# A change to a kernel

A Trainium2 kernel in Tile. Each change is traced through the code before it is run; then its result is given, and at the end why.

## The inputs

From the reference program:

~~~python
D_MODEL = 2048
BATCH = 1
SEQ = 512
DEPTH = 1
HEAD_DIM = 128
D_MIX = D_MODEL
FOX_HEADS = 8
NSA_HEADS = 8
NSA_KV_HEADS = 2
NSA_GROUP = NSA_HEADS // NSA_KV_HEADS
CMP_LEN = 32
CMP_STRIDE = 16
CMP_HIDDEN = 2 * HEAD_DIM
SLC_LEN = 64
SLC_TOPK = 16
WINDOW = 512
Q_BLOCK = 128
D_FF = ((8 * D_MODEL // 3 + 255) // 256) * 256
ROPE_THETA = 10000.0
NORM_EPS = 1e-6
MASK_VALUE = -1e30
SEL_BONUS = 1e6
D_IN = (3 * FOX_HEADS * HEAD_DIM + FOX_HEADS + NSA_HEADS * HEAD_DIM
        + 6 * NSA_KV_HEADS * HEAD_DIM + 3 * NSA_HEADS)
kernel_name = "hymba_fox_nsa_adaln_block"
_drawn_inputs = setup_inputs
def setup_inputs(seed: int = 0) -> dict:
    key = jax.random.key(seed)
    ks = jax.random.split(key, 24)
    f32 = jnp.float32
    nrm = lambda k, shape, s: jax.random.normal(k, shape, f32) * s
    L = DEPTH
    x = jax.random.normal(ks[0], (BATCH, SEQ, D_MODEL), f32)
    c = jax.random.normal(ks[1], (BATCH, D_MODEL), f32)
    offset = jax.random.randint(ks[2], (BATCH, 1), 0, 1024, dtype=jnp.int32)
    positions = offset + jnp.arange(SEQ, dtype=jnp.int32)[None, :]
    return {
        "x": x,
        "c": c,
        "positions": positions,
        "w_ada": nrm(ks[3], (L, D_MODEL, 6 * D_MODEL), 0.5 * D_MODEL ** -0.5),
        "b_ada": nrm(ks[4], (L, 6 * D_MODEL), 0.02),
        "norm_attn": 1.0 + nrm(ks[5], (L, D_MODEL), 0.02),
        "norm_ffn": 1.0 + nrm(ks[6], (L, D_MODEL), 0.02),
        "w_in": nrm(ks[7], (L, D_MODEL, D_IN), D_MODEL ** -0.5),
        "b_fgate": 2.0 + nrm(ks[8], (L, FOX_HEADS), 0.5),
        "cmp_pos": nrm(ks[9], (L, CMP_LEN, HEAD_DIM), 0.02),
        "w_kc1": nrm(ks[10], (L, CMP_LEN * HEAD_DIM, CMP_HIDDEN), (CMP_LEN * HEAD_DIM) ** -0.5),
        "w_kc2": nrm(ks[11], (L, CMP_HIDDEN, HEAD_DIM), CMP_HIDDEN ** -0.5),
        "w_vc1": nrm(ks[12], (L, CMP_LEN * HEAD_DIM, CMP_HIDDEN), (CMP_LEN * HEAD_DIM) ** -0.5),
        "w_vc2": nrm(ks[13], (L, CMP_HIDDEN, HEAD_DIM), CMP_HIDDEN ** -0.5),
        "beta_fox": 1.0 + nrm(ks[14], (L, FOX_HEADS * HEAD_DIM), 0.02),
        "beta_nsa": 1.0 + nrm(ks[15], (L, NSA_HEADS * HEAD_DIM), 0.02),
        "w_out": nrm(ks[16], (L, D_MIX, D_MODEL), D_MIX ** -0.5),
        "w_gate": nrm(ks[17], (L, D_MODEL, D_FF), D_MODEL ** -0.5),
        "w_up": nrm(ks[18], (L, D_MODEL, D_FF), D_MODEL ** -0.5),
        "w_down": nrm(ks[19], (L, D_FF, D_MODEL), D_FF ** -0.5),
        "final_norm": 1.0 + nrm(ks[20], (D_MODEL,), 0.02),
    }
def setup_inputs(seed=0):
    import zlib
    import numpy as np
    out = dict(_drawn_inputs(seed))
    spreads = {}
    factors = {'norm_attn': 8.0,
     'norm_ffn': 8.0,
     'cmp_pos': 8.0,
     'beta_fox': 8.0,
     'beta_nsa': 8.0,
     'final_norm': 2.878}
    for name, (base, spread) in spreads.items():
        noise = np.random.default_rng([zlib.crc32(name.encode()), seed]).standard_normal(out[name].shape)
        drawn = base * np.exp(spread * noise) if base else spread * noise
        out[name] = __import__('jax').numpy.asarray(drawn.astype(out[name].dtype))
    for name, factor in factors.items():
        out[name] = (out[name] * factor).astype(out[name].dtype)
    return out
~~~

## The kernel

This version passes the check below. Parts that the changes do not touch are left out, as marked.

~~~python
from contextlib import ExitStack
import numpy as np
import concourse.bass as bass
import concourse.tile as tile
from concourse import mybir
from concourse._compat import with_exitstack
F32 = mybir.dt.float32
F32R = mybir.dt.float32r
I32 = mybir.dt.int32
AF = mybir.ActivationFunctionType
OP = mybir.AluOpType
AX = mybir.AxisListType
P = 128
T = 512
NT = T // P
D = 2048
ND = D // P
DFF = 5632
HD = 128
FH = 8
# ... lines 21 to 27 left out
R_C, R_D, R_F, R_V = 1.0, 1.0, 1.0, 0.6
SCALE = HD ** -0.5
NCMP = 31
C_QF, C_KF, C_VF, C_FL = 0, 1024, 2048, 3072
# ... lines 32 to 58 left out
def _pi_parts():
    out, rest = [], TWO_PI
    for _ in range(3):
        e = 2.0 ** (np.floor(np.log2(rest)) - 7)
        v = np.floor(rest / e) * e
        out.append(float(v))
        rest -= v
    out.append(float(np.float32(rest)))
    return out
@with_exitstack
def hymba_block(ctx: ExitStack, tc: tile.TileContext, x, c, positions, w_ada, b_ada, norm_attn,
                norm_ffn, w_in, b_fgate, cmp_pos, w_kc1, w_kc2, w_vc1, w_vc2, beta_fox, beta_nsa,
                w_out, w_gate, w_up, w_down, final_norm, cst, out):
    nc = tc.nc
    x, out = x[0], out[0]
    w_ada, w_in, w_out = w_ada[0], w_in[0], w_out[0]
    w_gate, w_up, w_down = w_gate[0], w_up[0], w_down[0]
    w_kc1, w_kc2, w_vc1, w_vc2 = w_kc1[0], w_kc2[0], w_vc1[0], w_vc2[0]
    def pool(stack, name, bufs=1, **kw):
        return stack.enter_context(tc.tile_pool(name=name, bufs=bufs, **kw))
    con = pool(ctx, "con")
    aw = ExitStack()
    act = pool(aw, "act")
    wts = pool(aw, "wts")
    pk = ExitStack()
    ps = pool(pk, "ps", space=bass.MemoryType.PSUM)
    dram = pool(ctx, "dram", space=bass.MemoryType.DRAM)
    n_uid = [0]
    def uid(s):
        n_uid[0] += 1
        return f"{s}_{n_uid[0]}"
    SETS = {"mm": 4, "s": 3, "o": 1}
    BANKS_A = ["mm"] * 4
    BANKS_B = ["s", "s", "s", "o"]
    ctx.enter_context(tc.manual_schedule(engines={mybir.EngineType.SP}))
    def bank(tag, shape=(P, T)):
        return ps.tile(list(shape), F32, tag=tag, name=uid("ps" + tag), bufs=SETS[tag])
    def split_ap(t):
        return t.bitcast(F32)
# ... lines 98 to 101 left out
    md = ExitStack()
    mid = pool(md, "mid")
    st = ExitStack()
    early = pool(st, "early")
    st.enter_context(tc.manual_schedule())
    crow = early.tile([ND, P], F32, name="crow")
# ... lines 108 to 125 left out
    bfg = con.tile([P, FH], F32, name="bfg")
    nc.gpsimd.dma_start(bfg, b_fgate.to_broadcast([P, FH]))
    sl = con.tile([P, ND], F32, name="sl")
    se = con.tile([P, ND], F32, name="se")
    b = bank("o")
    nc.tensor.transpose(b[:, 0:ND], crow, ident[0:ND, 0:ND])
    crow = b[:, 0:ND]
    nc.scalar.activation(se, crow, AF.Exp, scale=-1.0)
# ... lines 134 to 148 left out
    def rows_of(r, tag, s):
        b = bank(tag)
        for t in range(NT):
            nc.tensor.matmul(b[:, t * P:(t + 1) * P], r[:, t:t + 1].to_broadcast([P, P]), ident,
                             start=True, stop=True)
        nc.scalar.copy(s, b)
        return s
    ssq = con.tile([P, NT], F32, name="ssq")
    ssq4 = early.tile([P, NT, 4], F32, name="ssq4")
    xT = early.tile([P, ND, T], F32, name="xT")
    tags = BANKS_A + BANKS_B
    for t in range(NT):
        for g in range(4):
            src = xtok[t, g // 2][:, g % 2, :]
            b = bank(tags[(t * 4 + g) % 8], (P, 4, P))
# ... lines 164 to 176 left out
    b = bank("s")
    nc.tensor.transpose(b[:, 0:P], rows1, ident)
    nc.vector.tensor_copy(vec[:, 0:P], b[:, 0:P])
    b = bank("s")
# ... lines 181 to 184 left out
    beta = vec[:, 128:144]
    fin = vec[:, 144:160]
    posT = vec[:, 160:192]
    rstd1 = rows_of(rstd_of(ssq, D, "rs1"), "mm", early.tile([P, T], F32, name="rstd1"))
    mod = con.tile([P, 96], F32, name="mod")
    spare, n_split = [], [0]
    def load_w(parts, ct, nk=2, extra=None, src=None, width=T, bufs=3):
        return fetch_w(parts, ct, nk, extra, src, width, bufs)()
    def fetch_w(parts, ct, nk=2, extra=None, src=None, width=T, bufs=3):
        pl = src or wts
        wr = pl.tile([P, nk, width], F32, tag="wr", name=uid("wr"), bufs=bufs)
        w = 0
        for part, n in parts:
            nc.sync.dma_start(wr[:, :, w:w + n], part(ct * nk * P, nk))
            w += n
        held = []
        def high():
# ... lines 202 to 206 left out
                wh = pl.tile([P, nk, width], F32R, tag="wh", name=uid("wh"), bufs=2)
                wl = pl.tile([P, nk, width], F32R, tag="wl", name=uid("wl"), bufs=2)
            todo = [(slice(0, w), wr[:, :, 0:w])]
            if extra is not None:
                e = extra[:, ct * nk:(ct + 1) * nk, :]
                todo.append((slice(w, w + e.shape[2]), e))
            held.extend((wh, wl, todo))
# ... lines 214 to 217 left out
        def low(sc, v):
            nc.vector.tensor_tensor(held[1][:, :, sc], v, split_ap(held[0])[:, :, sc], op=OP.subtract)
# ... lines 220 to 227 left out
        def high_now():
            early_high.append(1)
# ... lines 230 to 232 left out
    def cols(wd, c0, n):
        def f(r0, nk):
            return wd[r0:r0 + nk * P, c0:c0 + n].rearrange("(k p) n -> p k n", p=P)
        return (f, n)
    def cols2(wd, c0, step, cnt, n):
        return [cols(wd, c0 + i * step, n) for i in range(cnt)]
    def mm_ws(dst, wh, wl, k, w0, ah, al, first, last):
        w = slice(w0, w0 + P)
        nc.tensor.matmul(dst, wh[:, k, w], ah, start=first, stop=False)
        nc.tensor.matmul(dst, wh[:, k, w], al, start=False, stop=False)
        nc.tensor.matmul(dst, wl[:, k, w], ah, start=False, stop=last)
    def mm_as(dst, wh, wl, ah, al, first, last, **kw):
        nc.tensor.matmul(dst, ah, wh, start=first, stop=False, **kw)
        nc.tensor.matmul(dst, al, wh, start=False, stop=False, **kw)
        nc.tensor.matmul(dst, ah, wl, start=False, stop=last, **kw)
    def gemm(parts, a, nchunk, outs, extra=None, order=None, n_ada=0, n_cmp=0, n_att=0, k0=0, k1=None,
             hook=None, start=0, first=()):
        order = list(range(nchunk)) if order is None else order
# ... lines 251 to 257 stand in the diff
                for k in range(2):
                    i = ct * 2 + k
                    piece(wh, wl, k, a[order[i]], i == start, i == nchunk - 1)
                if 2 * n + 2 in (len(pieces) - len(pieces) % 2, 2 * len(pieces)):
                    att.run(n_att)
            if hook is not None:
                hook(ct)
    def ahead(parts, ct=0, extra=None):
        w = load_w(parts, ct, extra=extra)
        return [lambda: w]
    def bank_pieces(out):
        kind, w0, n, b = out
        def ws(wh, wl, k, ahl, first, last):
            mm_ws(b, wh, wl, k, w0, *ahl, first, last)
        def tok(t):
            ts = slice(t * P, (t + 1) * P)
            def f(wh, wl, k, ahl, first, last):
                ah, al = ahl[0][:, ts], ahl[1][:, ts]
                if kind == "as":
                    mm_as(b[t][:, 0:n], wh[:, k, w0:w0 + n], wl[:, k, w0:w0 + n], ah, al, first, last)
                else:
                    pick = [v[:, k, 0:3 * P].rearrange("p (a b) -> p a b", b=P)[:, 0::2, :]
                            if kind == "as02" else v[:, k, w0:w0 + n] for v in (wh, wl)]
                    mm_as(b[t // 2][:, t % 2, :], pick[0], pick[1], ah, al,
                          first and t % 2 == 0, last, skip_group_check=True)
            return f
        return [ws] if kind == "ws" else [tok(t) for t in range(NT)]
    class Attention:
        def __init__(self):
            self.queue, self.wait, self.pv, self.credit = [], [], None, 0.0
        def step(self):
            if self.pv is not None:
# ... lines 290 to 295 left out
            if self.queue:
                it = self.queue.pop(0)
                it[0]()
                self.wait.append(it)
# ... lines 300 to 311 left out
    side_ada, side_cmp = [], []
    def pump(side, n):
        while n and side:
            try:
                next(side[0])
                n -= 1
            except StopIteration:
                side.pop(0)
    def ada_block(pl, sec, j, width=512, nj=2):
        acc = pl.tile([P, width], F32, tag="acc", name=uid("acc"), bufs=1)
        c0 = sec * D + j * width
        src = w_ada[:, c0:c0 + width].rearrange("(q p) n -> p q n", p=P)
        n = width // P
        for q0 in range(0, ND, nj):
            wr = wts.tile([P, nj, width], F32, tag="wr", name=uid("ad"), bufs=3)
            nc.sync.dma_start(wr, src[:, q0:q0 + nj, :])
            for q in range(nj):
                s = sl[:, q0 + q:q0 + q + 1]
                if q0 + q == 0:
                    nc.vector.tensor_scalar(acc, wr[:, q, :], s, None, op0=OP.mult)
                else:
                    nc.vector.scalar_tensor_tensor(acc, wr[:, q, :], s, acc, op0=OP.mult, op1=OP.add)
            yield
        b = bank("s")
        for i in range(n):
            nc.tensor.matmul(b[:, i:i + 1], acc[:, i * P:(i + 1) * P], one_col, start=True, stop=True,
                             skip_group_check=True)
        m0 = sec * ND + j * n
        nc.vector.tensor_tensor(mod[:, m0:m0 + n], b[:, 0:n], b_mod[:, m0:m0 + n], op=OP.add)
    a_vec = con.tile([P, 2, ND], F32, name="a_vec")
    def scale_vec(which, i0, n):
        s0 = (1 if which == 0 else 4) * ND + i0
        nv = n_attn if which == 0 else n_ffn
        nc.vector.scalar_tensor_tensor(a_vec[:, which, i0:i0 + n], mod[:, s0:s0 + n], 1.0,
                                       nv[:, i0:i0 + n], op0=OP.add, op1=OP.mult)
    def act_tile(name, i):
        h = act.tile([P, T], F32R, tag="ah", name=uid(name + "h"), bufs=ND)
        l = act.tile([P, T], F32R, tag="al", name=uid(name + "l"), bufs=ND)
        return h, l
    def modulate(which, i, src, rb, pl):
        return modulate_b(*modulate_a(which, i, src, rb, pl))
    def modulate_a(which, i, src, rb, pl):
        sh = mod[:, (0 if which == 0 else 3) * ND + i:(0 if which == 0 else 3) * ND + i + 1]
        t = pl.tile([P, T], F32, tag="mt", name=uid("mt"), bufs=2)
        nc.vector.scalar_tensor_tensor(t, src, a_vec[:, which, i:i + 1], rb, op0=OP.mult, op1=OP.mult)
        h, l = act_tile("u", i)
        nc.scalar.activation(h, t, AF.Identity, bias=sh)
        return h, l, t, sh
    def modulate_b(h, l, t, sh):
        nc.vector.scalar_tensor_tensor(l, t, sh, split_ap(h), op0=OP.add, op1=OP.subtract)
        return h, l
    cosT = sinT = None
    def tables():
# ... lines 365 to 371 left out
        for dst, turn in ((sinT, 0.0), (cosT, 0.25)):
# ... lines 373 to 377 left out
            nc.vector.tensor_scalar(kk, kk, MAGIC, None, op0=OP.subtract)
# ... lines 379 to 391 left out
    S0 = [bank(t) for t in BANKS_B]
    S1 = [bank("mm") for _ in range(3)]
    p_qn = [cols(w_in, C_QN, 512)]
    p_cmp = [cols(w_in, C_KC, 512)]
    p_s1 = [cols(w_in, C_KS, 256), cols(w_in, C_KW, 128)]
    part = None
    u = []
    NJ = ND // 2
    HJ = NJ // 2
# ... lines 401 to 406 left out
    def unit(w, k, i, n, m, outs):
        return lambda: bank_pieces(("ws", m * P, P, outs[m]))[0](w[0], w[1], k, u[i], i == 0, i == n - 1)
    def units(w, pr, outs, n):
        return [unit(w, k, 2 * pr + k, n, m, outs) for k in range(2) for m in range(len(outs))]
    def keep_half():
# ... lines 412 to 418 left out
        S0[:] = [bank(t) for t in BANKS_B]
    xsp = dram.tile([ND, P, T], F32, name="xsp")
# ... lines 421 to 428 left out
    tiles, accs, rows, sums, halves, fetched, todo = {}, {}, {}, {}, {}, {}, []
# ... lines 430 to 432 left out
    while step < SLOTS + 8 or todo:
        j, r = divmod(step, 8)
        if j < NJ:
            tiles[step] = early.tile([P, 2, T], F32, tag="adw", name=uid("ad"), bufs=ADW)
            for i, sec in ((0, 1), (1, 0)):
                c0 = sec * D + j * 256
                nc.sync.dma_start(tiles[step][:, :, i * 256:(i + 1) * 256],
                                  w_ada[:, c0:c0 + 256].rearrange("(q p) n -> p q n", p=P)[:, 2 * r:2 * r + 2, :])
# ... lines 441 to 444 left out
        i = AT.get(r, 3) if j < NJ else AT_END.get(r, 3)
        if 1 < j <= NJ and i < len(fetched[j - 1]):
            w = fetched[j - 1][i]()
            halves.setdefault(j - 1, []).append(w)
            pr = 2 * (j - 1 - HJ) + i // 2
            if j > HJ and i != 1:
                todo += units(w, pr, S0, ND)
# ... lines 452 to 464 left out
        if 0 <= n < SLOTS and on_pe(n):
            jj, q = n // 8, 2 * (n % 8) + 1
            first = n == 0 or not on_pe(n - 1)
            if first:
                rows[jj] = bank("mm")
            nc.tensor.matmul(rows[jj], sl[:, q:q + 1].to_broadcast([P, P]), tiles[n][:, 1, :],
                             start=first, stop=not on_pe(n + 1))
# ... lines 472 to 476 left out
        if n is not None:
            jj = n // 8
            sums[jj] = bank("mm")
            for av, one in ((rows.pop(jj), one_col[0:1, :]), (accs.pop(jj), one_col)):
                for i in range(4):
                    nc.tensor.matmul(sums[jj][:, i:i + 1], av[:, i * P:(i + 1) * P], one,
                                     start=one is not one_col and i == 0, stop=one is one_col,
                                     skip_group_check=True)
        n = due(step, 1)
        if n is not None:
            jj = n // 8
            for k2, sec in ((0, 1), (1, 0)):
                m0 = sec * ND + 2 * jj
# ... lines 490 to 496 left out
        if n is not None:
            u.extend([modulate_b(*h) for h in pend])
            jj = n // 8
            if jj == 0:
                halves[0].append(fetched[0][1]())
            if jj < HJ:
                todo += units(halves[jj][0], jj, S0, ND // 2) + units(halves[jj][1], jj, S1, ND)
            if jj == HJ - 1:
                todo.append(keep_half)
        n = due(step, 3 if step < SLOTS else 2)
        if n is not None and n // 8 >= HJ:
            todo += units(halves[n // 8][1], n // 8, S1, ND)
        for _ in range(3 if step >= 8 * HJ + LAGS[3] else 1 + (len(todo) > KEEP)):
# ... lines 510 to 514 left out
        if step == SLOTS + 6:
            z_first = [fetch_w(p_qn, HJ + i) for i in range(3)]
            w = z_first[0]()
            z_first[0] = lambda w=w: w
    for i in range(ND):
        nc.sync.dma_start(xsp[i], xT[:, i, :])
    st.close()
    at = ExitStack()
    pa = pool(at, "pa")
    pb = pool(at, "pb")
    ca = pa.tile([P, K_ALL - K_CM], F32, name="ca")
    cmask, cneg = ca[:, 0:P], ca[:, P:]
    def sc_tile(name):
        return pa.tile([P, T], F32, tag="sc", name=uid(name), bufs=5)
    def pair(tag, bufs, name, shape=(P, T)):
        return (pa.tile(list(shape), F32R, tag=tag + "h", name=uid(name + "h"), bufs=bufs),
                pa.tile(list(shape), F32R, tag=tag + "l", name=uid(name + "l"), bufs=bufs))
    def roped(src, dst, scale, ct, snt, n):
        sw = sc_tile("sw")[:, 0:n]
        r = sc_tile("r")[:, 0:n]
        nc.scalar.activation(sw[0:64], src[64:128], AF.Copy, scale=scale)
        nc.scalar.activation(sw[64:128], src[0:64], AF.Copy, scale=scale)
        nc.vector.scalar_tensor_tensor(r, src, scale, ct, op0=OP.mult, op1=OP.mult)
# ... lines 538 to 541 left out
        nc.vector.tensor_tensor(l, r, split_ap(h), op=OP.subtract)
    def evac_pair(src, dst, scale=None):
        h, l = dst
        if scale is None:
            nc.scalar.copy(h, src)
            nc.vector.tensor_tensor(l, src, split_ap(h), op=OP.subtract)
        else:
            nc.scalar.activation(h, src, AF.Copy, scale=scale)
            nc.vector.scalar_tensor_tensor(l, src, scale, split_ap(h), op0=OP.mult, op1=OP.subtract)
# ... lines 551 to 558 left out
    def v_banks():
        return [bank("mm", (P, 2, 256)) for _ in range(2)]
# ... lines 561 to 565 left out
    def q_tmp(name):
        return pa.tile([P, T], F32, tag="qh", name=uid(name), bufs=6)
    kch = pa.tile([P, 2, 32], F32R, name="kch")
    kcl = pa.tile([P, 2, 32], F32R, name="kcl")
    vch = pa.tile([P, 2, P], F32R, name="vch")
    vcl = pa.tile([P, 2, P], F32R, name="vcl")
    def compress(which, w1, w2d):
        hb = bank("s", (P, 256))
        for s in range(2):
# ... lines 575 to 580 left out
            for g in range(2):
                raw = q_tmp("cr").rearrange("p (l b) -> p l b", b=32)
# ... lines 583 to 587 left out
            for l0 in range(16 * s, 16 * s + 16, 2):
                wr = sc_tile("w1")
                nc.sync.dma_start(wr.rearrange("p (l n) -> p l n", n=256),
                                  w1[l0 * P:(l0 + 2) * P, :].rearrange("(l p) n -> p l n", p=P))
                w = pair("k", 6, "w1")
# ... lines 593 to 601 left out
        ht = pa.tile([P, 2, 2, 32], F32, name=f"ht{which}")
        nc.vector.memset(ht, 0.0)
        g1 = q_tmp("g1")[0:63, 0:256]
        g2 = q_tmp("g2")[0:63, 0:256]
        nc.scalar.copy(g1, hb[0:63])
        nc.vector.tensor_tensor(g2, g1, g1, op=OP.mult)
        nc.vector.tensor_scalar(g2, g2, 0.044715 * GC, GC, op0=OP.mult, op1=OP.add)
        nc.vector.tensor_tensor(g2, g2, g1, op=OP.mult)
        nc.scalar.activation(g2, g2, AF.Tanh)
        nc.vector.tensor_scalar(g2, g2, 1.0, 0.5, op0=OP.add, op1=OP.mult)
        nc.vector.tensor_tensor(g2, g1, g2, op=OP.mult)
        yield
        b = bank("s", (P, 2, 64))
# ... lines 615 to 618 left out
        if which == 0:
            b = bank("s", (P, 2, 32))
            for m in range(2):
                nc.tensor.matmul(b, w2[:, m, :], ht[:, m], start=m == 0, stop=m == 1)
            sw = q_tmp("kcsw")[:, 0:64].rearrange("p (g b) -> p g b", b=32)
            kr = pa.tile([P, 2, 32], F32, name="kcr")
# ... lines 625 to 632 left out
            nc.vector.tensor_tensor(kcl, kr, split_ap(kch), op=OP.subtract)
        else:
            for g in range(2):
                b = bank("s", (P, P))
                for m in range(2):
                    hr = pa.tile([P, 4, 32], F32, tag="hr", name=uid("hr"), bufs=1)
# ... lines 639 to 642 left out
        yield
    def z_qn(g, nxt, **kw):
        Z = [bank("mm") for _ in range(4)]
        gemm([cols(w_in, C_QN + 512 * g, 512)], u, ND, [("ws", i * P, P, Z[i]) for i in range(4)], **kw)
        w = nxt()
        if g == 0:
            for i in range(4):
                nc.vector.tensor_tensor(part[:, i, :], part[:, i, :], Z[i], op=OP.add)
        for i in range(4):
            qn[4 * g + i] = pair("q", 6, "qn")
            roped(part[:, i, :] if g == 0 else Z[i], qn[4 * g + i], SCALE, cosT, sinT, T)
        return w
    wsm = pa.tile([P, T], F32, tag="osum", name="wsm").rearrange("p (k n) -> p k n", n=32)
# ... lines 656 to 662 stand in the diff
    bks = [bank("mm", (P, 288)) for _ in range(NT)]
    gemm(p_v0, u, ND, [("as", 0, 288, bks)], extra=wsm, n_cmp=7, first=w_v0)
    p_v1 = cols2(w_in, C_VS + P, 256, 3, P)
    w_v1 = ahead(p_v1)
    tri = sc_tile("tri")
    nc.sync.dma_start(tri, cst[:, K_TRI:K_TRI + T])
    zsm = pa.tile([P, NT, 32], F32, name="zsm")
    vn = {0: v_tiles()}
    for t in range(NT):
        nc.scalar.copy(zsm[:, t, :], bks[t][:, 256:288])
        evac_pair(bks[t][:, 0:256], (vn[0][0][:, t, :], vn[0][1][:, t, :]))
    lf = pa.tile([P, NT, 8], F32, name="lf")
    la = pa.tile([P, NT, 8], F32, name="la")
    lb = pa.tile([P, NT, 8], F32, name="lb")
    nc.vector.tensor_tensor(lf, zsm[:, :, 0:8], bfg[:, None, :].to_broadcast([P, NT, 8]), op=OP.add)
    nc.scalar.activation(la, lf, AF.Abs)
    nc.scalar.activation(la, la, AF.Exp, scale=-1.0)
    nc.scalar.activation(la, la, AF.Ln, bias=1.0)
    nc.vector.tensor_scalar(lb, lf, 0.0, None, op0=OP.min)
    nc.vector.tensor_tensor(lf, lb, la, op=OP.subtract)
    gate = pa.tile([P, NT, 24], F32, name="gate")
    nc.scalar.activation(gate, zsm[:, :, 8:32], AF.Exp, scale=-1.0)
    nc.vector.tensor_scalar(gate, gate, 1.0, None, op0=OP.add)
    nc.vector.reciprocal(gate, gate)
    b = bank("s")
    for t in range(NT):
        nc.tensor.matmul(b[0:8, t * P:], lf[:, t, :], tri[:, 0:T - t * P],
                         start=t == 0, stop=t == NT - 1)
    cumd = dram.tile([8, 4, T], F32, name="cumd")
    cum = [pa.tile([8, T], F32R, tag="sc", name=f"cum{i}", bufs=5) for i in range(4)]
    nc.scalar.copy(cum[0], b[0:8, :])
    nc.vector.tensor_tensor(cum[1], b[0:8, :], split_ap(cum[0]), op=OP.subtract)
    for i in range(2):
        nc.vector.tensor_scalar(cum[2 + i], split_ap(cum[i]), -1.0, None, op0=OP.mult)
    for i in range(4):
        nc.gpsimd.dma_start(cumd[:, i, :], split_ap(cum[i]))
# ... lines 699 to 705 stand in the diff
        box = {}
        def score(t):
            def f():
                n = (t + 1) * P
                qs = slice(t * P, n)
                s = bank("s")[:, 0:n]
                nc.tensor.matmul(s, qp[0][:, qs], kp[0][:, 0:n], start=True, stop=False)
                nc.tensor.matmul(s, qp[0][:, qs], kp[1][:, 0:n], start=False, stop=False)
                nc.tensor.matmul(s, qp[1][:, qs], kp[0][:, 0:n], start=False, stop=bias is None)
                if bias is not None:
                    L, R, r0 = bias
                    nc.tensor.matmul(s, L[r0:r0 + 4, qs], R[r0:r0 + 4, 0:n], start=False, stop=True)
                nc.vector.tensor_tensor(s[:, qs], s[:, qs], cs[:, K_NEG:K_NEG + P], op=OP.add)
                mx = pa.tile([P, 1], F32, tag="mx", name=uid("mx"), bufs=4)
                ls = pa.tile([P, 1], F32, tag="ls", name=uid("ls"), bufs=4)
# ... lines 721 to 724 left out
                if gcol is not None:
# ... lines 726 to 729 left out
        def flip(t):
            def f():
# ... lines 732 to 734 left out
                tb = bank("s", (P, NT, P))
# ... lines 736 to 739 left out
        def pv():
            if first:
                obank["o"] = bank("o")
                if pre is not None:
                    pre(obank["o"])
            n = 3 * NT
            for i, (vi, pi, k) in enumerate([(vi, 0, k) for k in range(NT) for vi in range(2)]
                                            + [(0, 1, k) for k in range(NT)]):
                nc.tensor.matmul(obank["o"][:, k * P:], vp[vi][:, k, v0:v0 + P],
                                 box["hl"[pi]][:, 4 * k:3 * k + NT, :], start=first and pre is None and i == 0,
                                 stop=pv_done is not None and i == n - 1)
            if pv_done is not None:
                pv_done(obank["o"])
        return [(score(t), flip(t), pv if t == NT - 1 else None) for t in range(NT)]
    def head_out(grp, h):
        def f(ob):
# ... lines 756 to 758 left out
            if h == 0:
                osum[grp] = [pa.tile([P, T], F32, tag="osum", name=f"osum{grp}")]
                nc.scalar.activation(osum[grp][0], ob, AF.Square)
# ... lines 762 to 764 left out
            if grp == 0 and h == FH - 1:
                osum[grp].append(sq)
            else:
                nc.gpsimd.tensor_tensor(osum[grp][0], osum[grp][0], sq, op=OP.add)
        return f
    def sum_rstd(tiles, n, tag, name, b=None):
        b = bank(tag) if b is None else b
        for i, a in enumerate(tiles):
            for t in range(NT):
                nc.tensor.matmul(b[:, t:t + 1], a[:, t * P:(t + 1) * P], one_col, start=i == 0 and t == 0,
                                 stop=i == len(tiles) - 1, skip_group_check=True)
        return rstd_of(b[:, 0:NT], n, name)
    def nsa_items(g):
        box = {}
        def score(t):
            def f():
                qs = slice(t * P, (t + 1) * P)
                sb = bank("s", (P, 4, 32))
# ... lines 783 to 791 left out
                m4 = pa.tile([P, 4], F32, tag="m4", name=uid("m4"), bufs=2)
                nc.vector.tensor_reduce(m4, p, axis=AX.X, op=OP.max)
                nc.vector.tensor_tensor(p, p, m4.unsqueeze(2).to_broadcast([P, 4, 32]), op=OP.subtract)
# ... lines 795 to 803 left out
        def flip(t):
            def f():
# ... lines 806 to 808 left out
                tb = bank("s", (P, P))
# ... lines 810 to 829 left out
    bkk = bank("mm")
    gemm(p_v1, u, ND, [("ws", P, P, bkk), ("as02", 0, 2 * P, bks)], n_ada=1, n_att=R_C, first=w_v1)
    w_q1 = ahead([cols(w_in, C_QN + 512, 512)])
# ... lines 833 to 835 left out
    p_qk = [[cols(w_in, c + 256 * pr, 256) for c in (C_QF, C_KF)] for pr in range(4)]
    w_qk = z_qn(1, lambda: ahead(p_qk[0]), n_ada=1, n_att=R_D, first=w_q1)
# ... lines 838 to 841 left out
    def mix_chunk(src, i, rb):
        (nc.gpsimd if i >= FH or i % 2 else nc.vector).tensor_tensor(src, src, rb, op=OP.mult)
        h, l = act_tile("y", i)
        nc.scalar.activation(h, src, AF.Copy, scale=beta[:, i:i + 1])
        nc.vector.scalar_tensor_tensor(l, src, beta[:, i:i + 1], split_ap(h), op0=OP.mult, op1=OP.subtract)
        y[i] = (h, l)
    def reload(i):
        o = sc_tile("or")
        nc.sync.dma_start(o, osp[i])
        return o
    def mix_nsa():
        while "r" not in rs_n:
            yield
        rb = rows_of(rs_n["r"], "s", q_tmp("rbn"))
        yield
        for h in range(NH):
            mix_chunk(reload(8 + h), 8 + h, rb)
            yield
# ... lines 860 to 869 stand in the diff
        for i in range(2):
            q = pair("q", 6, "qf")
            evac_pair(Z[i], q, SCALE)
            k = pair("k", 6, "kf")
            evac_pair(Z[2 + i], k)
            qk.append((q, k))
        bks = v_banks()
        gemm(p_vf, u, ND, [("as2", 0, 256, bks)], n_ada=1, n_att=R_V,
             hook=mix_hook if pr == 3 else None, first=w_vf)
        if pr < 3:
            w_qk = ahead(p_qk[pr + 1])
        vf = v_evac(bks)
        if pr % 2 == 0:
            L = mid.tile([P, T], F32R, tag="cos", name=uid("L"))
            R = mid.tile([P, T], F32R, tag="sin", name=uid("R"))
            nc.vector.memset(split_ap(L), 1.0)
            nc.vector.memset(split_ap(R), 1.0)
            for i in range(4):
                h = 2 * pr + i
                nc.gpsimd.dma_start(split_ap(L)[32 * i:32 * i + 2, :], cumd[h, 0:2, :])
                nc.gpsimd.dma_start(split_ap(R)[32 * i + 2:32 * i + 4, :], cumd[h, 2:4, :])
        if pr == 0:
            att.queue.append((lambda: None,
                              lambda: rs_n.update(r=sum_rstd(osum[1], NH * HD, "s", "rsn")), None))
        for i in range(2):
            h = 2 * pr + i
            att.queue += branch_items(qk[i][0], qk[i][1], vf, i * P, None, (L, R, 32 * (h % 4)),
# ... lines 897 to 918 stand in the diff
    fs = ExitStack()
    ring1 = pool(fs, "ring1", side="right", reuse_waits="tile")
    rs = ExitStack()
    res = pool(rs, "res", side="right", reuse_waits="tile")
    wo = ExitStack()
    pf = sqp = pool(wo, "pf")
    hT = [res.tile([P, T], F32, name=f"hT{i}") for i in range(ND)]
    hsd = [dram.tile([P, T], F32, name=f"hsd{i}") for i in range(ND)]
    def add_sq(src, i, acc, name):
        if i == 0:
            acc["t"] = sqp.tile([P, T], F32, tag="osum", name=name)
            nc.scalar.activation(acc["t"], src, AF.Square)
            return
# ... lines 932 to 935 left out
        else:
            sum_tok(acc, sq, False, i == ND - 1)
    def sum_tok(acc, a, first, last):
        for t in range(NT):
            nc.tensor.matmul(acc["b"][:, t:t + 1], a[:, t * P:(t + 1) * P], one_col, start=first and t == 0,
                             stop=last, skip_group_check=True)
    def res_add(i0, Z, sec, acc, name):
        for m in range(len(Z)):
            i = i0 + m
            nc.vector.scalar_tensor_tensor(hT[i], Z[m], mod[:, sec * ND + i:sec * ND + i + 1], hT[i],
                                           op0=OP.mult, op1=OP.add)
            if acc is not None:
                add_sq(hT[i], i, acc, name)
    KG, NG, HT = ND // 2, DFF // 256, T // 2
# ... lines 950 to 954 left out
    def w_load(s):
        g, k = divmod(s, KG)
        c = slice(g * HT, (g + 1) * HT)
        raw[s] = ring1.tile([P, 4, HT], F32, tag="raw", name=uid("raw"), bufs=6)
        nc.sync.dma_start(raw[s][:, 0:2, :], wu_v[:, :, k, c])
        nc.sync.dma_start(raw[s][:, 2:4, :], wg_v[:, :, k, c])
    def w_sums(s):
        f, t = raw[s], ring1.tile([P, 4, HT], F32, tag="sum", name=uid("sum"), bufs=2)
        nc.vector.tensor_tensor(t[:, 0:2, :], f[:, 1:3, :], f[:, 0:1, :].to_broadcast([P, 2, HT]), op=OP.add)
        nc.vector.tensor_tensor(t[:, 2, :], t[:, 0, :], f[:, 2, :], op=OP.add)
        nc.vector.tensor_tensor(t[:, 3, :], t[:, 2, :], f[:, 3, :], op=OP.add)
        sums[s] = t
    def x_high(s):
        hx[s] = ring1.tile([P, 3, HT], F32R, tag="hx", name=uid("hx"), bufs=3)
        nc.scalar.copy(hx[s], raw[s][:, 1:4, :])
    def x_low(s):
        lx[s] = ring1.tile([P, 3, HT], F32R, tag="lx", name=uid("lx"), bufs=4)
        nc.scalar.activation(lx[s], raw[s][:, 1:4, :], AF.Copy, scale=-1.0)
        nc.gpsimd.dma_start(split_ap(lx[s]), raw[s][:, 1:4, :], accum_op=OP.add)
# ... lines 974 to 976 left out
    def s_split(s):
# ... lines 978 to 980 left out
        nc.vector.tensor_tensor(ls[s], sums[s], split_ap(hs[s]), op=OP.subtract)
    V, tmix, ur = {}, {}, {}
    def u_raw(k):
        ur[k] = []
        for i in (k, k + KG):
            dst = hT[i] if k < 5 else ev.tile([P, T], F32, tag="ev", name=uid("ur"), bufs=6)
            nc.vector.scalar_tensor_tensor(dst, hT[i], a_vec[:, 1, i:i + 1], rb, op0=OP.mult, op1=OP.mult)
            ur[k].append(dst.rearrange("p (a b) -> p a b", b=HT))
    def u_mix(k, eng):
        a, b = ur[k]
        t = ring2.tile([P, 4, HT], F32, tag="tmix", name=uid("tmix"), bufs=2)
        eng.tensor_tensor(t[:, 0, :], a[:, 1, :], a[:, 0, :], op=OP.subtract)
        eng.tensor_tensor(t[:, 3, :], b[:, 1, :], t[:, 0, :], op=OP.subtract)
        eng.tensor_tensor(t[:, 2, :], b[:, 1, :], a[:, 1, :], op=OP.subtract)
        eng.tensor_tensor(t[:, 1, :], t[:, 3, :], b[:, 0, :], op=OP.subtract)
        tmix[k] = t
    def u_split(k):
# ... lines 998 to 1001 left out
        sa, sb = (mod[:, 3 * ND + i:3 * ND + i + 1] for i in (k, k + KG))
        for lo, n, v, sh in ((0, 1, a[:, 0:1, :], sa), (1, 2, b, sb), (3, 2, t[:, 0:2, :], None),
                            (5, 1, t[:, 2:3, :], dsh[:, k:k + 1]), (6, 1, t[:, 3:4, :], sb)):
            d = slice(lo, lo + n)
            if sh is None:
                nc.scalar.copy(h[:, d, :], v)
                nc.vector.tensor_tensor(l[:, d, :], v, split_ap(h)[:, d, :], op=OP.subtract)
            else:
                nc.scalar.activation(h[:, d, :], v, AF.Identity, bias=sh)
                nc.vector.scalar_tensor_tensor(l[:, d, :], v, sh, split_ap(h)[:, d, :], op0=OP.add, op1=OP.subtract)
# ... lines 1012 to 1034 left out
    def evac(g):
        g2, g1, u1, u2 = (ev_tile() for _ in range(4))
        tt = nc.vector.tensor_tensor
        nc.scalar.copy(g2, B["P1"])
        tt(g1, g2, B["P2"], op=OP.add)
        tt(g2, g2, B["P6"], op=OP.subtract)
        tt(u1, g2, B["P7"], op=OP.add)
        tt(g2, g2, B["P5"], op=OP.subtract)
        tt(u2, B["P5"], u1, op=OP.subtract)
        tt(g2, g2, B["P3"], op=OP.add)
        tt(u1, u1, B["P4"], op=OP.add)
        return g, g1, g2, u1, u2
    def glu(g, g1, g2, u1, u2):
        nc.scalar.activation(g1, g1, AF.Silu)
        nc.scalar.activation(g2, g2, AF.Silu)
        nc.vector.scalar_tensor_tensor(u1, u1, -1.0, g1, op0=OP.mult, op1=OP.mult)
        nc.vector.tensor_tensor(u2, u2, g2, op=OP.mult)
# ... lines 1052 to 1086 stand in the diff
    nc.vector.tensor_tensor(dsh, mod[:, 3 * ND + KG:4 * ND], mod[:, 3 * ND:3 * ND + KG], op=OP.subtract)
    r2 = rstd_of(hsum["b"][:, 0:NT], D, "rs2")
# ... lines 1089 to 1096 stand in the diff
    ev = pool(es, "ev", reuse_waits="tile")
    ring2 = pool(us, "ring2", reuse_waits="tile")
    upool = [pool(us, "u0", reuse_waits="tile")]
    ada5, acc5 = {}, {}
    def ada_load(n):
        j, q = divmod(n, 4)
        ada5[n] = ring2.tile([P, 4, HT], F32, tag="tmix", name=uid("ad"), bufs=2)
        c = slice(5 * D + j * HT, 5 * D + (j + 1) * HT)
        nc.sync.dma_start(ada5[n], w_ada[q * T:(q + 1) * T, c].rearrange("(q p) n -> p q n", p=P))
    def ada_add(n, i):
        j, q = n // 4, 4 * (n % 4) + i
        w, s1 = ada5[n][:, i, :], sl[:, q:q + 1]
        if q == 0:
            acc5[j] = ring2.tile([P, HT], F32, tag="acc", name=uid("acc"), bufs=2)
# ... lines 1111 to 1113 left out
    def ada_sum(j):
# ... lines 1115 to 1119 left out
        m0 = 5 * ND + 2 * j
        nc.vector.tensor_tensor(mod[:, m0:m0 + 2], b[:, 0:2], b_mod[:, m0:m0 + 2], op=OP.add)
    rb = ps2.tile([P, T], F32, tag="y", name=uid("py"), bufs=8)
    for t in range(NT):
        nc.tensor.matmul(rb[:, t * P:(t + 1) * P], r2[:, t:t + 1].to_broadcast([P, P]), ident, start=True, stop=True)
    w_sums(3)
# ... lines 1126 to 1133 left out
    for s in range(S):
        g, k = divmod(s, KG)
        if s + 6 < S:
            w_load(s + 6)
        if s + 3 < KG:
            u_raw(s + 3)
            if s + 3 == KG - 1:
                rs.close()
                upool.append(pool(us1, "u1", side="right", reuse_waits="tile"))
# ... lines 1143 to 1148 left out
        if 4 <= s + 3 < S:
            x_low(s + 3)
        if 3 <= s + 2 < S:
            x_high(s + 2)
            if s + 2 > 3:
                w_sums(s + 2)
# ... lines 1155 to 1162 left out
        if k == KG - 1 and s < S - 1:
# ... lines 1164 to 1167 left out
            late.append(lambda e=e: glu(*e))
# ... lines 1169 to 1171 left out
    ft = ExitStack()
    hT = []
# ... lines 1174 to 1176 left out
    hT += [hp.tile([P, T], F32, name=f"hU{i}") for i in range(5)]
    wts = region("wts2")
    pf = region("pf2")
    f_pool = {("h", 0): region("fh0")}
    sqp = region("hp1")
    hT += [sqp.tile([P, T], F32, name=f"hU{i}") for i in range(5, ND)]
# ... lines 1183 to 1190 left out
    def banks4():
        which[0] ^= 1
        return [bank(t) for t in (BANKS_B if which[0] else BANKS_A)]
    def h_tile(i):
        r = pf.tile([P, T], F32, tag="hr", name=uid("hr"), bufs=8)
# ... lines 1196 to 1202 left out
        nc.vector.tensor_tensor(l, r, split_ap(h), op=OP.subtract)
        return h, l
    w_first = [fetch_w([cols(w_down, 0, 512)], 0)]
# ... lines 1206 to 1211 left out
    ms.close()
    kk.close()
    pk = ExitStack()
    ps = pool(pk, "ps3", space=bass.MemoryType.PSUM, reuse_waits="tile")
    a += [h_tile(i) for i in range(6, 12)]
    for p, ph in enumerate(phases):
# ... lines 1218 to 1220 left out
        for g in range(4):
            Z = banks4()
            def hook(ct):
                if p == 0 and ct == 2:
                    for i in range(4 * g, 4 * g + 4):
                        nc.sync.dma_start(hT[i], hsd[i])
                if p == 3 and g == 3 and ct == 2:
                    fsum["b"] = bank("o")
                    sum_tok(fsum, fsum["t"], True, False)
                if nxt and (ct % 2 or nk < 12):
                    b.append(h_tile(nxt.pop(0)))
            gemm([cols(w_down[P * ph[0]:], 512 * g, 512)], a, nk, [("ws", m * P, P, Z[m]) for m in range(4)],
                 hook=hook, first=w_first if p == 0 and g == 0 else ())
            res_add(4 * g, Z, 5, fsum if p == 3 else None, "fsum")
        a = b
    rf = rstd_of(fsum["b"][:, 0:NT], D, "rs3")
    for i in range(ND):
        nc.scalar.activation(hT[i], hT[i], AF.Copy, scale=fin[:, i:i + 1])
    for t in range(NT):
        for g in range(4):
            b = bank(tags[(t * 4 + g) % 8])
            for i in range(4):
                nc.tensor.transpose(b[:, i * P:(i + 1) * P], hT[4 * g + i][:, t * P:(t + 1) * P], ident)
            ot = pf.tile([P, T], F32, tag="hr", name=uid("ot"), bufs=8)
            if g % 2:
                nc.vector.tensor_scalar(ot, b, rf[:, t:t + 1], None, op0=OP.mult)
            else:
                nc.scalar.activation(ot, b, AF.Copy, scale=rf[:, t:t + 1])
# ... lines 1249 to 1252 left out
_INS = ["x", "c", "positions", "w_ada", "b_ada", "norm_attn", "norm_ffn", "w_in", "b_fgate", "cmp_pos",
        "w_kc1", "w_kc2", "w_vc1", "w_vc2", "beta_fox", "beta_nsa", "w_out", "w_gate", "w_up", "w_down",
        "final_norm"]
def kernel(**inputs):
# ... lines 1257 to 1260 left out
    for name in _INS + ["cst"]:
        a = _constants() if name == "cst" else np.ascontiguousarray(inputs[name])
        arrays[f"in_{name}_dram"] = a
        args.append(nc.dram_tensor(f"in_{name}_dram", a.shape, mybir.dt.from_np(a.dtype),
                                   kind="ExternalInput").ap())
    args.append(nc.dram_tensor("out_0_dram", (1, T, D), F32, kind="ExternalOutput").ap())
# ... lines 1267 to 1270 left out
~~~

## The check

Each version is built for the chip and then run in the instruction-level simulator with its race detector on. The run must end, and the outputs must be finite and agree with the reference within bounds. A version can fail by a data race, a semaphore race, a deadlock, NaN or inf, wrong values, a read of memory that it has not written, or a refusal by the build. The simulator fills memory that was never written with NaN and refuses most reads of bytes that still belong to an earlier tile. Tile gives a tile its slot at its first write; tiles of one tag take their slots in the order in which the code first writes them, while other ready work may be reordered; a deadlock over slots is found when the kernel is built. The race detector takes semaphore waits and drains, with what follows from them, as order. Queue order serves between TensorE's matmuls and transposes, except in the row-tile case below; on another engine it does not order a compute instruction's write after an earlier compute instruction's read, whatever the distance. It also counts as data races, when nothing orders them, two engines on one PSUM bank and 32-partition quadrant, reads included; two matmuls from different row tiles of one tiling mode into one bank and quadrant; and two Pool instructions in which different Q7 cores both read or both write the same 16 partitions, the cores being counted from each operand's start partition. A wait on an engine's compute instruction covers its earlier compute instructions. Most reads of SBUF or PSUM bytes last written under another tensor's name are refused, padding included.

## Change 1, to the kernel above

~~~diff
--- before.py
+++ after.py
@@ -251,7 +251,7 @@
         for ct in range(k0 // 2, (nchunk if k1 is None else k1) // 2):
             i = ct - k0 // 2
             wh, wl = first[i]() if i < len(first) else load_w(parts, order[2 * ct] // 2, extra=extra)
-            pump(side_ada, n_ada)
+            pump(side_ada, n_ada(ct) if callable(n_ada) else n_ada)
             pump(side_cmp, n_cmp if ct > 1 else ct)
             pieces = [x for o in outs for x in bank_pieces(o)]
             for n, piece in enumerate(pieces):
@@ -656,7 +656,7 @@
     nc.sync.dma_start(wsm[:, :, 0:8], w_in[:, C_FL:C_FL + 8].rearrange("(k p) n -> p k n", p=P))
     nc.sync.dma_start(wsm[:, :, 8:32], w_in[:, C_GN:C_GN + 24].rearrange("(k p) n -> p k n", p=P))
     p_v0 = cols2(w_in, C_VS, 512, 2, P)
-    w_v0 = z_qn(0, lambda: ahead(p_v0, extra=wsm), k0=ND // 2, start=ND // 2, first=z_first)
+    w_v0 = z_qn(0, lambda: ahead(p_v0, extra=wsm) + ahead(p_v0, 1, extra=wsm), k0=ND // 2, start=ND // 2, first=z_first)
     nc.sync.dma_start(ca, cst[:, K_CM:])
     side_cmp.append(compress(0, w_kc1, w_kc2))
     side_cmp.append(compress(1, w_vc1, w_vc2))
@@ -699,7 +699,7 @@
     pump(side_cmp, 1000)
     spare.append(mid)
     todo_ada = [(sec, j) for sec in (2, 3, 4) for j in range(4)]
-    side_ada.extend(ada_block(pa, sec, j) for sec, j in todo_ada[:9])
+    side_ada.extend(ada_block(pa, sec, j) for sec, j in todo_ada[:10])
     osp = dram.tile([FH + NH, P, T], F32, name="osp")
     osum = {}
     def branch_items(qp, kp, vp, v0, gcol, bias, pv_done, obank, first, pre=None):
@@ -860,10 +860,11 @@
     side_mix = [mix_nsa()]
     def mix_hook(ct):
         if ct >= 1:
-            pump(side_mix, 1 if ct == 1 else 2)
+            pump(side_mix, 1)
     for pr in range(4):
         Z = [bank("mm") for _ in range(4)]
-        gemm(p_qk[pr], u, ND, [("ws", i * P, P, Z[i]) for i in range(4)], n_ada=1, n_att=R_F, first=w_qk)
+        gemm(p_qk[pr], u, ND, [("ws", i * P, P, Z[i]) for i in range(4)],
+             n_ada=lambda ct: 1 + (pr > 1 and ct % 2), n_att=R_F, first=w_qk)
         p_vf = [cols(w_in, C_VF + 256 * pr, 256)]
         w_vf = ahead(p_vf)
         qk = []
@@ -897,22 +898,54 @@
                                       head_out(0, h), {}, True)
     while "r" not in rs_n:
         att.step()
-    pump(side_mix, 1000)
     def out_group(i0, n, tags):
         Z = [bank(t) for t in tags[:n]]
-        return [cols(w_out, i0 * P, n * P)], y, ND, [("ws", m * P, P, Z[m]) for m in range(n)]
+        return p_out[i0], y, ND, [("ws", m * P, P, Z[m]) for m in range(n)]
     order = list(range(8, 16)) + list(range(8))
-    g0 = out_group(0, 4, BANKS_A)
-    gemm(*g0, order=order, n_ada=1, n_att=1.25, k1=8)
+    groups = [(0, 4, BANKS_A), (4, 2, BANKS_B), (6, 4, BANKS_A), (10, 4, BANKS_B), (14, 2, BANKS_A)]
+    p_out = {i0: [cols(w_out, i0 * P, n * P)] for i0, n, _ in groups}
+    def load_out(i0, ct):
+        return load_w(p_out[i0], order[2 * ct] // 2)
+    def products(g, ct, w):
+        gemm(*g, order=order, k0=2 * ct, k1=2 * ct + 2, first=[lambda: w])
+    g0 = out_group(*groups[0])
+    gemm(*g0, order=order, n_ada=1, n_att=1.25, k1=8, hook=lambda ct: pump(side_mix, 2 if ct == 0 else 1000))
+    w1 = [load_out(4, ct) for ct in range(2)]
     att.drain()
-    rb = rows_of(sum_rstd(osum[0], FH * HD, "o", "rsf"), "o", q_tmp("rbf"))
-    fox = order[8:]
-    def fox_hook(ct):
-        for h in fox[2 * ct:2 * ct + 2]:
-            mix_chunk(reload(h), h, rb)
-    g1 = out_group(4, 2, BANKS_B)
-    gemm(*g1, order=order, n_ada=1, k1=8, hook=fox_hook)
     pump(side_ada, 1000)
+    ms = ExitStack()
+    ms.enter_context(tc.manual_schedule())
+    fox = {h: reload(h) for h in range(4)}
+    r = sum_rstd(osum[0], FH * HD, "o", "rsf")
+    g1 = out_group(*groups[1])
+    products(g1, 0, w1[0])
+    rb = rows_of(r, "o", q_tmp("rbf"))
+    w1.append(load_out(4, 2))
+    products(g1, 1, w1[1])
+    def fox_pair(h):
+        for i in (h, h + 1):
+            nc.vector.tensor_tensor(fox[i], fox[i], rb, op=OP.mult)
+        for i in (h, h + 1):
+            y[i] = act_tile("y", i)
+            nc.scalar.activation(y[i][0], fox[i], AF.Copy, scale=beta[:, i:i + 1])
+        for i in (h, h + 1):
+            nc.vector.scalar_tensor_tensor(y[i][1], fox[i], beta[:, i:i + 1], split_ap(y[i][0]),
+                                           op0=OP.mult, op1=OP.subtract)
+        if h + 5 < FH:
+            for i in (h + 4, h + 5):
+                fox[i] = reload(i)
+    fox_pair(0)
+    w1.append(load_out(4, 3))
+    products(g1, 2, w1[2])
+    fox_pair(2)
+    w0 = [load_out(0, 4)]
+    products(g1, 3, w1[3])
+    fox_pair(4)
+    w0.append(load_out(0, 5))
+    products(g0, 4, w0[0])
+    fox_pair(6)
+    w0.append(load_out(0, 6))
+    products(g0, 5, w0[1])
     spare.clear()
     at.close()
     md.close()
@@ -1052,35 +1085,47 @@
         nc.gpsimd.dma_start(hd[g][:, :, 0:HT], u1)
         nc.gpsimd.dma_start(hd[g][:, :, HT:], u2)
     hsum = {"n": 14}
-    side_ada.extend(ada_block(pf, sec, j) for sec, j in todo_ada[9:])
-    for i0, n, g in ((0, 4, g0), (4, 2, g1), (6, 4, BANKS_A), (10, 4, BANKS_B), (14, 2, BANKS_A)):
-        k0 = 8 if i0 < 6 else 0
-        if i0 >= 6:
-            g = out_group(i0, n, g)
-        def x_hook(ct):
-            if ct == k0 // 2 + 2:
+    side_ada.extend(ada_block(pf, sec, j) for sec, j in todo_ada[10:])
+    w, owed = w0[2], None
+    starts = [6, 4, 0, 0, 0]
+    n_ada = {4: range(4, 8), 6: range(8), 10: range(6)}
+    for n_grp, (i0, n, tags_) in enumerate(groups):
+        g = (g0, g1)[n_grp] if n_grp < 2 else out_group(i0, n, tags_)
+        c0 = starts[n_grp]
+        for ct in range(c0, 8):
+            if ct < 7:
+                nw = load_out(i0, ct + 1)
+            elif n_grp < 4:
+                nw = load_out(groups[n_grp + 1][0], starts[n_grp + 1])
+            pump(side_ada, ct in n_ada.get(i0, ()))
+            products(g, ct, w)
+            w = nw
+            if ct == c0 and owed is not None:
+                owed()
+            if ct == (7 if i0 == 0 else c0 + 2):
                 for i in range(i0, i0 + n):
                     nc.sync.dma_start(hT[i], xsp[i])
-            if i0 == 10 and 2 <= ct < 8:
-                w_load(ct - 2)
+            if i0 == 10 and ct >= 3:
+                w_load(ct - 3)
             if i0 == 14:
-                if ct == 2:
-                    hsum["b"] = bank("s")
-                    sum_tok(hsum, hsum["t"], True, False)
-                if 1 <= ct < 3:
-                    w_sums(ct - 1)
-                if 1 <= ct < 4:
-                    x_high(ct - 1)
-                if 1 <= ct < 5:
-                    x_low(ct - 1)
+                if ct == 0:
+                    w_load(5)
+                if ct in (1, 2, 5):
+                    w_sums({1: 0, 2: 1, 5: 2}[ct])
+                if ct in (1, 3, 5):
+                    x_high(ct // 2)
+                if ct in (2, 4, 6, 7):
+                    x_low((2, 4, 6, 7).index(ct))
                 if 3 <= ct < 5:
                     s_split(ct - 3)
                 if ct == 5:
-                    w_sums(2)
-        gemm(*g, order=order, k0=k0, hook=x_hook, n_ada=1)
-        res_add(i0, [o[3] for o in g[3]], 2, hsum, "hsum")
-        for i in range(i0, i0 + n):
-            nc.gpsimd.dma_start(hsd[i], hT[i])
+                    hsum["b"] = bank("s")
+                    sum_tok(hsum, hsum["t"], True, False)
+        def owed(i0=i0, n=n, g=g):
+            res_add(i0, [o[3] for o in g[3]], 2, hsum, "hsum")
+            for i in range(i0, i0 + n):
+                nc.gpsimd.dma_start(hsd[i], hT[i])
+    owed()
     pump(side_ada, 1000)
     scale_vec(1, 0, ND)
     dsh = con.tile([P, KG], F32, name="dsh")
@@ -1089,8 +1134,6 @@
     pk.close()
     wo.close()
     aw.close()
-    ms = ExitStack()
-    ms.enter_context(tc.manual_schedule())
     kk = ExitStack()
     ps2 = pool(kk, "ps2", space=bass.MemoryType.PSUM, reuse_waits="tile")
     es, us, us1 = ExitStack(), ExitStack(), ExitStack()
~~~

### Trace

1. The diff in order.
- `gemm`: `n_ada` may be callable.
- `w_v0`: two prefetched pairs, tags `wr`, `wh`, `wl`.
- `side_ada`: ten blocks rather than nine (tag `acc`, one "s" bank each at the end).
- `mix_hook`: one pump per `ct`. The `p_qk` gemm gets a lambda for `n_ada`.
- Output projection: `p_out`, `load_out`, `products`; `w1` loaded ahead; `side_mix` drained by a hook; manual schedule opened before the fox section; `fox_pair` on tag `sc`.
- Late loop: hand-placed loads, pumps, `owed`, ring1 calls at new `ct`. The old `ms` opening is removed.

2. `w_v0`. Does the second prefetch fit, and is it the right chunk? `ahead(p_v0, 1, extra=wsm)` reads rows from `1 * 2 * P` and `extra[:, 2:4, :]`. `gemm` takes `first[1]` at ct=1, where `order[2]//2` is 1. `nxt()` runs after the Z gemm's matmuls, so two `wh` slots (bufs=2) are enough. ct=2 loads after ct=0's products. Order and count agree.

3. `n_ada=lambda ct: 1 + (pr > 1 and ct % 2)`. For pr=0 this is 1+False=1; for pr=2, ct=1 it is 2. The lambda runs within its own iteration, so `pr` is current. `pump` takes the integer.

4. `mix_hook`. Are y[8] and y[9] present before g0's first chunk? Seven pumps run (ct 1..7). With `r` set, pump 1 does `rb`, and pumps 2..7 make y[8]..y[13]. g0 ct=0 reads y[8], y[9]; its hook then pumps 2, giving y[14], y[15]. The rstd item for `r` is queued at pr=0, ahead of the heads queued in the pr loop, and three more pr rounds step attention. Fewer y tiles than before compete with u for the 16 `ah` slots. The item timing in `att.run` is not printed, but nothing printed contradicts it.

5. Fox section, `wh` slots. w1[0] and w1[1] fill at most both. `products(g1,0)` precedes `load_out(4,2)`; `products(g1,1)` precedes `load_out(4,3)`; `products(g1,2)` precedes `load_out(0,4)`; `products(g1,3)` precedes `load_out(0,5)`; `products(g0,4)` precedes `load_out(0,6)`. Each load follows the last read of the pair two before it, so manual order does not stall on these.

6. Fox section, `sc` (bufs=5). Four reloads, then `fox_pair(0)` reads 0 and 1 and reloads 4 and 5; `fox_pair(2)` reloads 6 and 7; for h=4, 9<8 is false. At most four of these reloads are live at once. y[0..1] exist before `products(g0,4)` (order[8]=0), and y[2..3] before `products(g0,5)`. `fox_pair(4)` and `fox_pair(6)` supply y[4..7] for ct=6, 7. Values and start flags hold: g0's `i == start` fires only at i=0, and `i == nchunk-1` at 15.

7. Fox section, banks. g0 holds four mm, g1 two s. `sum_rstd` uses "o", read by `rstd_of`; `rows_of` then takes "o" again after that read. No conflict.

8. `w0[2]` is loaded before `spare.clear()` and `md.close()` and read afterwards. If it were placed in `mid`, the read would follow the pool's close. The choice of pool stands in left-out lines 202 to 206, so this stays undecided.

9. Late loop, the ada pumps. `todo_ada[10:]` holds two blocks, A=(4,2) and B=(4,3). Each yields once per q0 in range(0,16,2), eight times, and its tail follows the eighth yield. `pump` does not decrement on StopIteration, so the pump that runs a tail also runs the next block's first step.
- Group i0=4, ct 4..7: pumps 1..4, A steps 1..4.
- Group i0=6, ct 0..7: pumps 5..12. Pumps 5..8 are A steps 5..8. Pump 9 (ct=4) is A's tail plus B step 1. Pumps 10..12 are B steps 2..4.
- Group i0=10, ct 0..5: pumps 13..18. Pumps 13..16 (ct 0..3) are B steps 5..8. Pump 17 (ct=4) is B's tail.

10. A's tail at group 6, ct=4: `b = bank("s")`. Group 4's two s banks were read by `owed()` after group 6's ct=0 products; group 6 itself holds mm banks. A slot is free, and the tail completes.

11. B's tail at group 10, ct=4. Who holds the s slots? `groups` gives `(10, 4, BANKS_B)`, so `Z = [bank(t) for t in tags[:n]]` is s, s, s, o. `SETS` gives "s": 3. All three were first written at ct=0 by `products(g, 0, w)` and accumulate until ct=7. The reader that frees them is `res_add` inside `owed()`, called in group 14 after its ct=0 products. The tail's `nc.tensor.matmul(b[:, i:i + 1], acc...)` is the first write of a fourth s tile and needs a slot now.

12. Could the scheduler move that tail after `owed`? `ms.enter_context(tc.manual_schedule())` with no engine list now stands before the fox section, and the removed opening stood after `aw.close()`. The late loop therefore keeps written order on TensorE: tail matmul, then ct=4..7 products, whose banks `res_add` reads. The tail waits on a release that waits on `res_add`, which waits on products queued behind the tail: a cycle.

13. Was this cycle present before? Three blocks with one pump per ct put tails at pumps 9, 17 and 25: group 6 ct=0, group 10 ct=0 and group 14 ct=0. At group 10 ct=0 the pump stood before that group's first writes, so the s banks were still free. The new counts move that tail to mid-group.

14. Remaining places. `raw` loads 0..4 fall at ct 3..7 and 5 in group 14: six slots. `sum` 2 at ct=5 follows `s_split(0)` at ct=3. `hx` takes three, `lx` four. `hsum["b"]` asks for an s bank at group 14 ct=5, after group 10's `owed`. These fit.

15. Ranking. The slot cycle in step 11 is fixed by printed counts and is found at build. The question in step 8 rests on unseen lines. The forecast is a deadlock over the "s" PSUM banks in group 10, at ct=4.

Verdict before the run: it deadlocks (chance of passing: 6 in 100).

### Result

The version deadlocked.

~~~text
DeadlockException: Deadlock detected!
Tile pss_1670_9150 (needed by I-9151, InstMatmult from kernel.py::337) is waiting for a slot of tag 's' of pool 'ps' (bufs=3); all of that tag's slots are held by pss_1642_8977, pss_1643_8978, pss_1644_8979.
Tile wh_1673_9185 (needed by I-9187, InstTensorCopy from kernel.py::215) is waiting for a slot of tag 'wh' of pool 'wts' (bufs=2); all of that tag's slots are held by wh_1663_9109, wh_1668_9146.
Tile wr_1686_9284 (needed by I-9285, InstDMACopy from kernel.py::198) is waiting for a slot of tag 'wr' of pool 'wts' (bufs=3); all of that tag's slots are held by wr_1672_9183, wr_1676_9216, wr_1680_9249.
If the tiles on a line above must be live at the same time, raise bufs= for their tag or give some of them another tag.
  line 1310, in kernel: with tile.TileContext(nc) as tc:
~~~

## Trying a fix

Steps 11 and 12 found it: `pss_1670_9150` is block B's tail bank, and `pss_1642_8977`, `pss_1643_8978`, `pss_1644_8979` are group 10's "s" accumulators; the `wh` and `wr` lines follow. `10: range(6)` sets it off. The tail must run after `owed()` frees those banks.

~~~diff
--- before.py
+++ after.py
@@ -1089,5 +1089,5 @@
     w, owed = w0[2], None
     starts = [6, 4, 0, 0, 0]
-    n_ada = {4: range(4, 8), 6: range(8), 10: range(6)}
+    n_ada = {4: range(4, 8), 6: range(8), 10: range(4), 14: range(1, 2)}
     for n_grp, (i0, n, tags_) in enumerate(groups):
         g = (g0, g1)[n_grp] if n_grp < 2 else out_group(i0, n, tags_)
~~~

Sixteen pumps now finish B's eight steps by group 10, ct=3. The seventeenth, at group 14, ct=1, runs its tail after `owed()` has read all three "s" banks; group 14 itself accumulates in "mm". At ct=5 `hsum["b"]` takes another free "s" slot, and `scale_vec` still follows the tail. The remaining risk is a fault hidden behind this deadlock, chiefly the unprinted pool choice for `w0[2]` of step 8. Chance of passing: 85 in 100.

The patched version passed the check.

The pass confirms that moving the second tail to group 14, ct=1, cures the deadlock; the patched version was not run on a chip. The patch gives up only the tail's place in group 10; the pump dropped at ct=5 had no step left to run. Running after `owed()` is not the only cure: with enough pumps before it, the tail could also stand ahead of group 10's first bank writes, as an old tail did in step 13. The doubt about `w0[2]` did not show as a fault in the check, though lines 202 to 206 remain unseen. The printed code shows no other place to mend.

## Why change 1 failed

The rule that decides the case is that a slot stays held until the last use of its tile, so an instruction in fixed order that needs a slot must not stand ahead of the work that frees it. It comes from the code, the bank count in `SETS`, and the message. Before the change, the tails fell at the first `ct` of a group, ahead of that group's own bank writes.

On a chip. The build stops while the instructions are being ordered, so no program exists and nothing reaches a chip.

The trace in hindsight. The forecast was right, and for the true cause. Steps 9, 11 and 12 decided it, and they hold when recounted against the code; so do the old tails in step 13.

Step 4 partly rested on unprinted attention timing, and step 8 on left-out lines 202 to 206. Step 12 read the effect of `manual_schedule()` from its use; the message bears it out. The patched version keeps the load of `w0[2]` across `md.close()` and the `mix_hook` pacing, so both doubts close for the check.

To carry over. When generator steps are placed by hand under a fixed schedule, count every pump, including the one that runs a tail, and check that a slot of the tail's PSUM tag is free there. Under such a schedule, a tail that needs a bank must not land inside a group holding all banks of that tag.
